# A change to a kernel

A Trainium2 kernel in raw Bass. Each change is traced through the code before it is run; then its result is given, and at the end why.

## The inputs

From the reference program:

~~~python
D_MODEL = 1024
BATCH = 1
SEQ = 1024
DEPTH = 1
EPS = 1e-6
CONV_DIM = 512
CONV_WIDTH = 31
NSA_HEADS = 8
NSA_KV_HEADS = 2
HEAD_DIM = 64
NSA_GROUP = NSA_HEADS // NSA_KV_HEADS
NSA_Q_DIM = NSA_HEADS * HEAD_DIM
NSA_KV_DIM = NSA_KV_HEADS * HEAD_DIM
CMP_LEN = 32
CMP_STRIDE = 16
CMP_HIDDEN = 128
SEL_BLOCK = 64
SEL_TOPK = 16
WINDOW = 512
Q_BLOCK = 128
FORCE_SCORE = 1e4
LRU_DIM = 512
LRU_HEADS = 8
LRU_BLOCK = LRU_DIM // LRU_HEADS
LRU_CONV_WIDTH = 4
LRU_C = 8.0
FFN_DIM = ((-(-8 * D_MODEL // 3)) + 255) // 256 * 256
IN_SIZES = [2 * CONV_DIM, NSA_Q_DIM, 6 * NSA_KV_DIM, 3 * NSA_HEADS, LRU_DIM, LRU_DIM]
IN_DIM = sum(IN_SIZES)
IN_SPLITS = [int(v) for v in np.cumsum(IN_SIZES)[:-1]]
N_BRANCH = 3
kernel_name = "hybrid_conv_nsa_rglru_adaln"
~~~

The reference program's inputs, by name, type and shape:

~~~text
x: float32 [1, 1024, 1024]
c: float32 [1, 1024]
w_mod: float32 [1, 1024, 6144]
b_mod: float32 [1, 6144]
norm_mix: float32 [1, 1024]
norm_ffn: float32 [1, 1024]
w_in: float32 [1, 1024, 3352]
conv_w_dw: float32 [1, 31, 512]
conv_b_dw: float32 [1, 512]
conv_ln_g: float32 [1, 512]
conv_ln_b: float32 [1, 512]
conv_w_out: float32 [1, 512, 1024]
nsa_pe_k: float32 [1, 32, 64]
nsa_w_ck1: float32 [1, 2048, 128]
nsa_w_ck2: float32 [1, 128, 64]
nsa_pe_v: float32 [1, 32, 64]
nsa_w_cv1: float32 [1, 2048, 128]
nsa_w_cv2: float32 [1, 128, 64]
nsa_w_out: float32 [1, 512, 1024]
lru_w_conv: float32 [1, 4, 512]
lru_b_conv: float32 [1, 512]
lru_w_a: float32 [1, 8, 64, 64]
lru_b_a: float32 [1, 512]
lru_w_x: float32 [1, 8, 64, 64]
lru_b_x: float32 [1, 512]
lru_lam: float32 [1, 512]
lru_w_out: float32 [1, 512, 1024]
w_merge: float32 [1, 1024, 3072]
b_merge: float32 [1, 3072]
w_out: float32 [1, 1024, 1024]
w_ffn_in: float32 [1, 1024, 5632]
w_ffn_out: float32 [1, 2816, 1024]
final_norm: float32 [1024]
~~~

## The kernel

This version passes the check below. Parts that the changes do not touch are left out, as marked.

~~~python
from contextlib import ExitStack
import numpy as np
import concourse.bass as bass
from concourse import mybir
F32 = mybir.dt.float32
F32R = mybir.dt.float32r
ALU = mybir.AluOpType
ACT = mybir.ActivationFunctionType
AX = mybir.AxisListType
P = 128
S = 1024
D = 1024
KT = D // P
TT = S // P
HW = 512
EPS = 1e-6
CONV = 512
CC = CONV // P
TAPS = 31
LTAPS = 4
HD = 64
HEADS = 8
CMP_LEN, CMP_STRIDE = 32, 16
NCMP = (S - CMP_LEN) // CMP_STRIDE + 1
# ... lines 25 to 28 left out
SLOPES = [2.0 ** (-8.0 * (h + 1) / HEADS) for h in range(HEADS)]
ROWS = {}
_n = 0
for _name, _len in (("b_mod", 48), ("norm_mix", 8), ("norm_ffn", 8), ("conv_b_dw", 4), ("conv_ln_g", 4),
                    ("conv_ln_b", 4), ("lru_b_conv", 4), ("lru_b_a", 4), ("lru_b_x", 4), ("lru_lam", 4),
                    ("b_merge", 24), ("c", 8)):
    ROWS[_name] = (_n, _len)
    _n += _len
NROWS = _n
LX, LG, QQ, KS_, KW_ = 0, 4, 8, 12, 13
KC_, VC_, VS_, VW_, GA_ = 0, 1, 2, 3, 4
NUX = 14
# ... lines 41 to 43 left out
def build(nc, t, out):
    ctx = ExitStack()
    with ctx:
        base = 16512
        def at(name, shape, dt, kb):
            return nc.alloc_sbuf_tensor_at(name, shape, dt, offset=base + int(kb * KB))
        def sem(name):
            return ctx.enter_context(nc.semaphore(name))
        PS = ctx.enter_context(nc.psum_tensor("PS", [P, 8, HW], F32))
        HH = at("HH", [P, KT, S], F32R, 0)
        HL = at("HL", [P, KT, S], F32R, 32)
        CV = at("CV", [P, CC + 1, S], F32, 64)
        UX = at("UX", [P, NUX, S], F32, 84)
# ... lines 57 to 60 left out
        WM = at("WM", [P, 4, 2 * D], F32, 116)
        ACC0 = at("ACC0", [P, 2 * D], F32, 196)
        HT = at("HT", [P, 2, HW], F32, 190)
        STK = at("STK", [P, 3, P], F32, 194)
        JUNK = at("JUNK", [P, D], F32, 64)
        MP = at("MP", [P, 2, D], F32, 178)
        ACC = at("ACC", [P, D], F32, 186)
# ... lines 68 to 77 left out
        VC = at("VC", [P, P], F32, 149)
        BC = at("BC", [P, TT, NCMP], F32, 149.5)
        BS = at("BS", [P, S], F32, 151.5)
        BW = at("BW", [P, WIN + P], F32, 155.5)
        PB = at("PB", [P, 2, 1728], F32, 178)
        QS = at("QS", [P, S], F32, 191.5)
        OT = at("OT", [P, 2, P], F32, 195.5)
        PT = at("PT", [P, 2, 4, P], F32, 196.5)
        SG = at("SG", [P, 2, HW], F32, 112)
        GM = at("GM", [P, S], F32, 80)
        WB = at("WB", [P, 2, CC, P], F32, 148)
        YT = at("YT", [P, HW], F32, 156)
        MA = at("MA", [P, 4, S], F32, 132)
        MB = at("MB", [P, 4, S], F32, 178)
        XR = at("XR", [P, S], F32, 152)
        RA = at("RA", [P, S], F32, 194)
        RI = at("RI", [P, S], F32, 198)
        SQ = at("SQ", [P, CC, HW], F32, 194)
        RS = at("RS", [P, 2, HW], F32, 152)
# ... lines 97 to 99 left out
        WOR = at("WOR", [P, 2, 4, HW], F32, 116)
        WOH = [at("WOH0", [P, KT, HW], F32R, 84), at("WOH1", [P, KT, HW], F32R, 132)]
        WOL = [at("WOL0", [P, KT, HW], F32R, 100), at("WOL1", [P, KT, HW], F32R, 180)]
        X1 = at("X1", [P, TT, D], F32, 148)
        XN = at("XN", [P, 4, D], F32, 64)
        HT2 = at("HT2", [P, 2, HW], F32, 80)
# ... lines 106 to 112 left out
        FH = at("FH", [P, 2, S], F32R, 140)
        FL = at("FL", [P, 2, S], F32R, 180)
        SA = at("SA", [P, 2, HW], F32, 188)
        FT = at("FT", [P, 2, HW], F32, 192)
        FNB = at("FNB", [P, D], F32, 64)
        CO = 204.0
        IDENT = at("IDENT", [P, P], F32, CO)
        ONES = at("ONES", [P, P], F32, CO + 0.5)
        COLS = at("COLS", [P, NROWS], F32, CO + 1.0)
        CW = at("CW", [P, CC, TAPS], F32, CO + 1.5)
        LCW = at("LCW", [P, CC, LTAPS], F32, CO + 2.0)
        MODC = at("MODC", [P, 48], F32, CO + 2.0625)
        SM = at("SM", [P, 128], F32, CO + 2.25)
        WAX = at("WAX", [P, 2, P], F32, CO + 2.78125)
        def sm(a, n):
            return SM[:, a:a + n]
        SSQ, RSTD, RTMP = sm(0, 8), sm(8, 8), sm(16, 8)
        GSC, GSH = sm(24, 8), sm(32, 8)
        SPT = [sm(40 + 4 * i, 4) for i in range(6)]
        SP8, NSP8 = sm(64, 4), sm(68, 4)
        ROWOK = sm(72, 1)
        CB = sm(73, 4)
        SLOPE, NSLOPE, QSC = sm(77, 2), sm(98, 2), sm(79, 1)
        NM = [sm(80, 3), sm(83, 3)]
# ... lines 137 to 139 left out
        def col(name, i=0, n=1):
            a = ROWS[name][0] + i
            return COLS[:, a:a + n]
# ... lines 143 to 166 left out
        att_q, att_qsc, att_sc, att_mx, att_ex, att_tg, att_ev, att_pg, att_oo = (
            sem("att_" + n) for n in ("q", "qsc", "sc", "mx", "ex", "tg", "ev", "pg", "oo"))
        att_step, gated, glu_done, conv_steps = sem("att_step"), sem("gated"), sem("glu_done"), sem("conv_steps")
# ... lines 170 to 172 left out
        ln_sum, ln_cent, ln_sq, ln_var, ln_rec, ln_rstd, ln_norm, y_conv_ready = (
            sem("ln_" + n) for n in ("sum", "cent", "sq", "var", "rec", "rstd", "norm", "y"))
        wb_loaded = [sem("wb_loaded0"), sem("wb_loaded1")]
        y_mm, y_used, sum_done, lru_step = sem("y_mm"), sem("y_used"), sem("sum_done"), sem("lru_step")
# ... lines 177 to 182 left out
        f_gate, f_prod, f_hi, f_lo = (sem("f_" + n) for n in ("gate", "prod", "hi", "lo"))
        o_mm, o_added = sem("o_mm"), sem("o_added")
        fn_loaded, rows_ready, out_stored = sem("fn_loaded"), sem("rows_ready"), sem("out_stored")
        def products(pe, bank, w, wl, slot, half, r, a=0, e=3 * KT):
            for n in range(a, e):
                wt, h = ((w, HH), (w, HL), (wl, HH))[n // KT]
                k = n % KT
                last = pe.matmul(PS[:, bank, :], wt[:, slot, k, :], h[:, k, half * HW:(half + 1) * HW],
# ... lines 191 to 193 left out
        def gate(eng, s, value):
            eng.wait_ge(s, value)
            eng.sem_inc(gated, 1)
        class Chain:
            def __init__(c, eng, s, base=0):
                c.eng, c.s, c.base, c.n = eng, s, base, 0
            def link(c, ins):
                c.n += 1
                ins.then_inc(c.s, 1)
                c.eng.wait_ge(c.s, c.base + c.n)
        STEPS = [(qi, g) for qi in reversed(range(TT)) for g in range(2)]
        NST = len(STEPS)
        def tiles(qi):
            lo = max(0, qi - WIN // P)
            return [(0, k, P * k) for k in range(qi + 1)] + \
                   [(1, k, S + P * (k - lo)) for k in range(lo, qi + 1)] + [(2, 0, S + WIN + P)]
# ... lines 210 to 212 left out
        for u in range(NST):
            GI.append(list(range(ng, ng + NGR[u])))
            TI.append(list(range(nt, nt + NGR[u])))
            ng, nt = ng + NGR[u], nt + NGR[u]
            if u % 2 == 0 and u:
                OI[u - 1] = nt
                nt += 1
# ... lines 220 to 230 stand in the diff
        w_mod = t["w_mod"][0].rearrange("(k p) n -> k p n", p=P)
        x_t = t["x"][0].rearrange("(t p) d -> p t d", p=P)
        KV = 2 * CONV + HEADS * HD
        LCOL = KV + 6 * P + 3 * HEADS
        CHUNKS = [(KV, KC_), (KV + P, VC_), (KV + 3 * P, VS_), (KV + 5 * P, VW_), (KV + 6 * P, GA_), (KV + 2 * P, KS_),
                  (KV + 4 * P, KW_)] + [(None, QQ + j) for j in range(4)]
# ... lines 237 to 240 left out
        def _(sp):
            for name, (a, n) in ROWS.items():
                src = t[name] if name == "c" else t[name][0:1, :]
                sp.dma_start(STK[a:a + n, 0, :], src.rearrange("a (r p) -> (a r) p", p=P)).then_inc(stack_loaded, 16)
            for c in range(CC):
                sp.dma_start(STK[TAPS * c:TAPS * (c + 1), 1, :], t["conv_w_dw"][0, :, c * P:(c + 1) * P]).then_inc(stack_loaded, 16)
# ... lines 247 to 253 left out
            def load_first(i):
# ... lines 255 to 257 left out
                if c0 is None:
                    for g in range(2):
                        a = 2 * CONV + g * 4 * HD + (u - QQ) * HD
# ... lines 261 to 284 left out
            with sp.Fori(0, 4) as j:
                for q, c0 in enumerate((0, CONV, LCOL, LCOL + CONV)):
                    sp.wait_ge(r1.lo, LOOPED * j + FIRST + q)
                    sp.dma_start(WR[:], w_in[:, :, bass.ds(j * P + c0, P)]).then_inc(r1.loaded[0], 16)
# ... lines 289 to 291 left out
            def load_gate_chunk(br, c, s_):
                gate(sp, r1.lo, 2 * c + (8 * br + s_ + 27))
                sp.dma_start(WR[:], wm[:, :, bass.ds(c * P + (s_ * 4 * P + (1, 2, 0)[br] * D), P)]).then_inc(r1.loaded[0], 16)
            def load_output_chunk(br, c, s_, first=False):
                if not first:
                    gate(sp, y_mm, 2 * c + (8 * br + s_ - 1))
                cols = bass.ds(c * P + s_ * 4 * P, P)
                if br == 0:
                    for g in range(2):
                        sp.dma_start(WB[g * HD:(g + 1) * HD, s_], wg[g, :, :, cols]).then_inc(wb_loaded[s_], 16)
                else:
                    sp.dma_start(WB[:, s_], wy[br][:, :, cols]).then_inc(wb_loaded[s_], 16)
            def load_merge(br, c):
                for s_ in range(2):
                    load_gate_chunk(br, c, s_)
                    load_output_chunk(br, c, s_)
            def load_wax(c, first=False):
# ... lines 309 to 312 left out
                for a, w in enumerate((t["lru_w_a"], t["lru_w_x"])):
                    for i in range(2):
                        src = w[0, bass.ds(2 * c + i, 1)].rearrange("a i j -> (a i) j")
                        sp.dma_start(WAX[i * HD:(i + 1) * HD, a, i * HD:(i + 1) * HD], src).then_inc(wax_loaded, 16)
# ... lines 317 to 331 left out
            def load_wo(q):
                sp.dma_start(WOR[:, q % 2], wo[:, 4 * (q % 2):4 * (q % 2) + 4, (q // 2) * HW:(q // 2 + 1) * HW]).then_inc(wo_loaded[q % 2], 16)
# ... lines 334 to 347 left out
            def load_ffn(m, first):
                for q in range(4):
                    if not (first and q < 2):
                        gate(sp, r3.lo, 4 * m + q - 1)
                    sp.dma_start(WR3[:, q % 2], wfi[:, :, bass.ds((2 * m + q // 2) * P + (q % 2) * FFN, P)]).then_inc(r3.loaded[q % 2], 16)
                    if q == 1:
# ... lines 354 to 357 left out
                        sp.dma_start(WFR[:], wfo[bass.ds(m, 1), :, :, :].rearrange("a p f n -> p (a f) n")).then_inc(wf_loaded, 16)
# ... lines 359 to 369 left out
        def _(pool):
# ... lines 371 to 374 left out
            for g in range(2):
                pool.memset(SLOPE[:, g:g + 1], SLOPES[4 * g]).then_inc(const_set, 1)
                pool.memset(NSLOPE[:, g:g + 1], -SLOPES[4 * g]).then_inc(const_set, 1)
            for g in range(2):
                pool.wait_ge(const_set, 6 + g)
                pool.memset(QSC[g * HD:(g + 1) * HD, :], HD ** -0.5 / SLOPES[4 * g]).then_inc(const_set, 1)
# ... lines 381 to 408 left out
            def scale(m):
                pool.wait_ge(wf_loaded, 16 * m + 16)
                pool.tensor_tensor(WFR[:], WFR[:], G2B[:].unsqueeze(1).to_broadcast([P, 2, D]), ALU.mult).then_inc(wf_scaled, 1)
# ... lines 412 to 432 left out
        def _(act):
            def stats(src, f, half, junk, waits):
                for i in range(4 * half, 4 * half + 4):
# ... lines 436 to 438 left out
                    act.activation(junk[:], src[:, i, :], ACT.Square, accum_out=SSQ[:, i:i + 1]).then_inc(f.square, 1)
                act.wait_ge(f.recip, half + 1)
                act.activation(RSTD[:, 4 * half:4 * half + 4], RTMP[:, 4 * half:4 * half + 4], ACT.Sqrt).then_inc(f.rstd, 1)
            def form(f, half, scale, shift, ht):
                for b in range(8 * half, 8 * half + 8):
# ... lines 444 to 447 left out
                    act.activation(ht[:, b % 2, :], PS[:, 4 + b % 4, :], ACT.Identity,
                                   bias=shift[:, k:k + 1], scale=scale[:, k:k + 1]).then_inc(f.plain, 1)
# ... lines 450 to 454 left out
            def hi(i, slot, loaded):
                act.wait_ge(r1.loaded[0], loaded)
                act.activation(WH[:, slot], WR[:], ACT.Copy).then_inc(r1.hi, 1)
            def put(i, dst, bank, func=ACT.Copy):
                for half in range(2):
                    act.wait_ge(r1.mm, 2 * i + 1 + half)
                    act.activation(dst[:, half * HW:(half + 1) * HW], PS[:, bank + half, :], func).then_inc(r1.out, 1)
# ... lines 462 to 464 left out
            def hidden(a):
                act.wait_ge(cmp_mm, a + 1)
                ch.link(act.activation(CB[:, a:a + 1], PS[:, 7, 0:1], ACT.Copy))
# ... lines 468 to 478 left out
            for i in range(FIRST):
                put(i, UX[:, CHUNKS[i][1], :], 2 * (i % 2))
                hi(i + 2, i % 2, LANDS[i + 2] if i + 2 < FIRST else 16 * (i + 3) + EXTRA)
                if i == 5:
                    for b in range(4):
                        act.wait_ge(vt_turned, b + 1)
                        act.activation(V[:, 4 * (b % 2):4 * (b % 2) + 4, b // 2, :], PS[:, 4 + b, :].rearrange("p (t f) -> p t f", t=4),
                                       ACT.Copy).then_inc(v_ready, 1)
# ... lines 487 to 489 left out
                    act.activation(gates[:, :, 0:2], logits[:, :, 1:3], ACT.Sigmoid).then_inc(v_ready, 1)
                    act.activation(gates[:, :, 2:3], logits[:, :, 0:1], ACT.Sigmoid).then_inc(v_ready, 1)
# ... lines 492 to 494 left out
                if i == 7:
                    act.wait_ge(cmp2_mm, 1)
                    act.activation(KC[:, 0:NCMP], PS[:, 5, 0:NCMP], ACT.Copy).then_inc(kvc_ready, 1)
# ... lines 498 to 501 left out
            act.activation(VC[0:NCMP, :], PS[0:NCMP, 5, 0:P], ACT.Copy).then_inc(kvc_ready, 1)
            act.wait_ge(r1.out, 2 * FIRST)
            act.wait_ge(const_set, 10)
            act.activation(QS[:], UX[:, QQ, :], ACT.Copy, scale=QSC).then_inc(att_q, 1)
            act.wait_ge(att_q, 1)
            with act.Fori(0, 4) as j:
                def exps(u):
                    qi, g = STEPS[u]
                    b, K, Kw = u % 2, P * (qi + 1), P * (min(qi, WIN // P) + 1)
                    act.wait_ge(att_mx, NST * j + u + 1)
                    for n, (a, e) in enumerate(((0, K), (S, S + Kw), (S + WIN + P, S + WIN + P + NCMP))):
                        act.activation(PB[:, b, a:e], PB[:, b, a:e], ACT.Exp, bias=NM[b][:, n:n + 1], scale=SLOPE[:, g:g + 1],
                                       accum_out=DEN[b][:, n:n + 1]).then_inc(att_ex, 1)
                def evac(u):
                    qi, g = STEPS[u]
                    n = len(tiles(qi))
                    for k in range(NGR[u]):
# ... lines 519 to 522 left out
                        act.activation(PT[:, GI[u][k] % 2, 0:m, :], PS[:, 4 + TI[u][k] % 2, 0:m * P].rearrange("p (a b) -> p a b", b=P),
                                       ACT.Copy).then_inc(att_ev, 1)
                def put_o(u):
                    qi = STEPS[u][0]
                    gate(act, att_tg, nt * j + OI[u] + 1)
                    act.activation(UX[:, bass.ds(j + QQ, 1), qi * P:(qi + 1) * P], PS[:, 4 + OI[u] % 2, 0:P], ACT.Copy).then_inc(att_ev, 1)
                def put_half(h):
                    q, half = h // 2, h % 2
                    if q == 1 and half == 0:
                        act.wait_ge(glu_done, 2 * j + 1)
                    if q == 3 and half == 0:
                        act.wait_ge(glu_done, 2 * j + 3)
                    cols = slice(half * HW, (half + 1) * HW)
                    dst = (CV[:, bass.ds(j + 1, 1), cols], SG[:, half, :], UX[:, bass.ds(j + LX, 1), cols], UX[:, bass.ds(j + LG, 1), cols])[q]
                    gate(act, r1.mm, 8 * j + (2 * FIRST + h + 1))
# ... lines 538 to 559 stand in the diff
                name_at = (1, 2, 0)[br] * KT + 4 * s_ + ROWS["b_merge"][0]
                bias = COLS[:, bass.ds(c + name_at, 1)]
                for half in range(2):
                    if not first:
                        act.wait_ge(y_used, 2 * e + half - 1)
                    gate(act, r1.mm, 2 * e + (54 + half + 1))
                    act.activation(GM[:, half * HW:(half + 1) * HW], PS[:, 2 * ((27 + s_) % 2) + half, :], ACT.Sigmoid,
                                   bias=bias).then_inc(r1.out, 1)
                if not (br == 2 and isinstance(c, int) and c == 3):
                    hi(None, (27 + s_) % 2, 16 * e + (16 * 30 + EXTRA))
            act.wait_ge(lam_abs, 1)
            act.activation(SPT[2], SPT[1], ACT.Exp, scale=-1.0).then_inc(lam_exp, 1)
            def lru(c, first=False):
                sig(0, c, 0, first)
                gate(act, lru_r, c + 1)
                ba, bx = ROWS["lru_b_a"][0], ROWS["lru_b_x"][0]
                act.activation(RA[:], PS[:, 6:8, :], ACT.Sigmoid, bias=COLS[:, bass.ds(c + ba, 1)]).then_inc(lru_rr, 1)
                gate(act, lru_i, c + 1)
                act.activation(RI[:], PS[:, 6:8, :], ACT.Sigmoid, bias=COLS[:, bass.ds(c + bx, 1)]).then_inc(lru_ab, 1)
                x0 = UX[:, bass.ds(c + LX, 1), :]
                act.activation(x0, RA[:], ACT.Tanh, scale=SP8[:, bass.ds(c, 1)]).then_inc(lru_ab, 1)
                gate(act, lru_ab, 3 * c + 2)
                act.activation(RA[:], RA[:], ACT.Exp, scale=NSP8[:, bass.ds(c, 1)]).then_inc(lru_ab, 1)
                lg = UX[:, bass.ds(c + LG, 1), :]
                act.activation(lg, lg, ACT.Gelu_apprx_tanh).then_inc(lru_gelu, 1)
                gate(act, lru_v, c + 1)
                act.activation(x0, x0, ACT.Sqrt).then_inc(lru_sq, 1)
                sig(0, c, 1)
            act.wait_ge(lru_x, 1)
            lru(0, True)
            with act.Fori(1, 4) as c:
                lru(c)
            sig(1, 0, 0)
            for half in range(2):
                cols = slice(half * HW, (half + 1) * HW)
                act.wait_ge(ln_cent, half + 1)
                if half:
                    act.wait_ge(ln_var, 1)
                act.activation(SQ[:], CV[:, 0:CC, cols], ACT.Square).then_inc(ln_sq, 1)
            sig(1, 0, 1)
            for half in range(2):
                act.wait_ge(ln_rec, half + 1)
                act.activation(RS[:, half, :], RS[:, half, :], ACT.Sqrt).then_inc(ln_rstd, 1)
            with act.Fori(1, 4) as c:
                sig(1, c, 0)
                sig(1, c, 1)
            for c in range(CC):
                act.wait_ge(ln_norm, 2)
                act.activation(CV[:, c, :], CV[:, c, :], ACT.Silu, bias=col("conv_ln_b", c),
                               scale=col("conv_ln_g", c)).then_inc(y_conv_ready, 1)
            def wo_hi_part(q):
                act.wait_ge(wo_scaled, q + 1)
                act.activation(WOH[q // 2][:, 4 * (q % 2):4 * (q % 2) + 4, :], WOR[:, q % 2], ACT.Copy).then_inc(wo_hi, 1)
# ... lines 613 to 616 left out
            with act.Fori(1, 3) as c:
                sig(2, c, 0)
                sig(2, c, 1)
            for s_ in range(2):
                sig(2, 3, s_)
            act.wait_ge(y_mm, 24)
            act.wait_ge(sum_done, 32)
            for k in range(KT):
                m = (MA, MB)[k // 4][:, k % 4, :]
                act.activation(HH[:, k, :], m, ACT.Copy).then_inc(m_hi, 1)
# ... lines 627 to 629 left out
            def ffn_hi(slot, loaded, mm=None):
# ... lines 631 to 633 left out
                act.activation(WH3[:, slot], WR3[:, slot], ACT.Copy).then_inc(r3.hi, 1)
# ... lines 635 to 640 left out
            def ffn(m, first, last):
                for fi in range(2):
                    for half in range(2):
                        act.wait_ge(r3.mm, 8 * m + 4 * fi + half + 1)
                        if not (first and fi == 0):
# ... lines 646 to 651 left out
                    if not first:
                        act.wait_ge(o_mm, 16 * m)
                    act.activation(FH[:, fi, :], FT[:].rearrange("p a b -> p (a b)"), ACT.Copy).then_inc(f_hi, 1)
                    if fi == 0:
                        act.wait_ge(wf_scaled, m + 1)
                        act.activation(WFH[:], WFR[:], ACT.Copy).then_inc(wf_hi, 1)
            ffn(0, True, False)
            with act.Fori(1, FP - 1) as m:
# ... lines 660 to 664 left out
        def _(pe):
            pe.wait_ge(stack_loaded, 16 * (len(ROWS) + 2 * CC))
            pe.wait_ge(const_set, 9)
            pe.transpose(PS[:, 0, 0:NROWS], STK[0:NROWS, 0, :], IDENT[0:NROWS, 0:NROWS])
            pe.transpose(PS[:, 1, 0:CC * TAPS], STK[0:CC * TAPS, 1, :], IDENT[0:CC * TAPS, 0:CC * TAPS])
            pe.transpose(PS[:, 2, 0:CC * LTAPS], STK[0:CC * LTAPS, 2, :], IDENT[0:CC * LTAPS, 0:CC * LTAPS]).then_inc(stack_t, 1)
            def turn(src, f, half, at0, blocks=range(KT)):
# ... lines 672 to 711 left out
            for i in range(FIRST):
# ... lines 713 to 725 left out
                if i == 5:
# ... lines 727 to 735 left out
                    for tok in range(TT):
                        last = pe.transpose(PS[:, 4, tok * n:(tok + 1) * n], UX[0:n, GA_, tok * P:(tok + 1) * P], IDENT[0:n, 0:n])
# ... lines 738 to 749 left out
            with pe.Fori(0, 4) as j:
                def scores(u):
                    qi, g = STEPS[u]
                    rows = slice(g * HD, (g + 1) * HD)
                    q = QS[rows, qi * P:(qi + 1) * P]
                    K, Kw = P * (qi + 1), P * (min(qi, WIN // P) + 1)
                    if u:
                        pe.wait_ge(att_mx, NST * j + u)
                    for b, (a, e) in enumerate(((0, min(K, HW)), (HW, K))):
                        if e > a:
                            pe.matmul(PS[:, b, 0:e - a], q, UX[rows, KS_, a:e], start=True, stop=True)
                    for b, (a, e) in enumerate(((K - Kw, K - Kw + min(Kw, HW)), (K - Kw + HW, K))):
                        if e > a:
                            pe.matmul(PS[:, 2 + b, 0:e - a], q, UX[rows, KW_, a:e], start=True, stop=True)
                    pe.matmul(PS[:, 3, P:P + NCMP], q, KC[rows, 0:NCMP], start=True, stop=True).then_inc(att_sc, 1)
                def beside(h, a, e):
                    q, half = h // 2, h % 2
                    if a == 0:
                        pe.wait_ge(r1.out, 8 * j + (2 * FIRST + h))
                        pe.wait_ge(r1.lo, LOOPED * j + (FIRST + q + 1))
                    products(pe, 7, WH, WL, (FIRST + q) % 2, half, r1, a, e)
                def turn_p(u, k):
                    qi, g = STEPS[u]
                    if TI[u][k] >= 2:
                        gate(pe, att_ev, nt * j + TI[u][k] - 1)
                    for i, (br, kt, a) in enumerate(tiles(qi)[4 * k:4 * k + 4]):
                        m = NCMP if br == 2 else P
                        last = pe.transpose(PS[0:m, 4 + TI[u][k] % 2, i * P:(i + 1) * P], PB[:, u % 2, a:a + m], IDENT[:])
                    last.then_inc(att_tg, 1)
                def turn_o(u):
                    pe.wait_ge(att_ev, nt * j + OI[u] - 1)
                    pe.wait_ge(att_oo, NST * j + u + 1)
                    pe.transpose(PS[:, 4 + OI[u] % 2, 0:P], OT[:, STEPS[u][0] % 2, :], IDENT[:]).then_inc(att_tg, 1)
                def pv(u, k):
                    qi, g = STEPS[u]
                    pe.wait_ge(att_ev, nt * j + TI[u][k] + 1)
                    if u and k == 0:
                        pe.wait_ge(att_oo, NST * j + u)
                    ts = tiles(qi)
                    for n in range(4 * k, min(4 * k + 4, len(ts))):
                        br, kt, a = ts[n]
                        m = NCMP if br == 2 else P
                        v = VC[0:m, g * HD:(g + 1) * HD] if br == 2 else V[:, kt, br, g * HD:(g + 1) * HD]
                        last = pe.matmul(PS[:, 6, br * HD:(br + 1) * HD], PT[0:m, GI[u][k] % 2, n - 4 * k, :], v,
                                         start=(n == 0 or ts[n - 1][0] != br), stop=(n + 1 == len(ts) or ts[n + 1][0] != br))
                    last.then_inc(att_pg, 1)
                pe.wait_ge(att_q, j + 1)
                scores(0)
                beside(0, 0, 3 * KT)
                for u in range(NST):
                    h, a, e = BESIDE[u]
                    mid = (a + e) // 2
                    if u < NST - 1:
                        scores(u + 1)
                    beside(h, a, mid)
                    pe.wait_ge(att_ex, 3 * NST * j + 3 * u + 3)
                    turn_p(u, 0)
                    if NGR[u] > 1:
                        turn_p(u, 1)
                    beside(h, mid, e)
                    for k in range(NGR[u]):
                        pv(u, k)
                        if k + 2 < NGR[u]:
# ... lines 813 to 819 stand in the diff
            Y = [[UX[:, QQ + k, :] for k in range(CC)], [UX[:, LG + k, :] for k in range(CC)], [CV[:, k, :] for k in range(CC)]]
            def merge(br, c, s_, between=None, first=False):
                e = 2 * c + (8 * br + s_)
                slot = (27 + s_) % 2
                pe.wait_ge(r1.lo, e + 28)
                pe.wait_ge(r1.out, 2 * e + 52)
# ... lines 826 to 829 left out
                pe.wait_ge(wb_loaded[s_], (32 * c + 32, 16 * c + 144, 16 * c + 208)[br])
                if not first:
                    pe.wait_ge(y_used, 2 * e)
                for half in range(2):
                    for k in range(CC):
                        last = pe.matmul(PS[:, 4 + half, :], WB[:, s_, k, :], Y[br][k][:, half * HW:(half + 1) * HW],
                                         start=(k == 0), stop=(k == CC - 1))
                last.then_inc(y_mm, 1)
            def lru_products(a, c):
                for half in range(2):
                    last = pe.matmul(PS[:, 6 + half, :], WAX[:, a, :], XR[:, half * HW:(half + 1) * HW], start=True, stop=True)
                last.then_inc((lru_r, lru_i)[a], 1)
            def lru(c, first=False):
                def r_part():
                    pe.wait_ge(wax_loaded, 64 * c + 64)
                    pe.wait_ge(lru_x, c + 1)
                    if not first:
                        pe.wait_ge(lru_ab, 3 * c)
                    lru_products(0, c)
                merge(0, c, 0, r_part, first)
                pe.wait_ge(lru_rr, c + 1)
                lru_products(1, c)
                merge(0, c, 1)
            lru(0, True)
            with pe.Fori(1, 4) as c:
# ... lines 855 to 860 stand in the diff
                    last.then_inc(ln_sum, 1)
            def ln_vars(half):
                pe.wait_ge(ln_sq, half + 1)
                for c in range(CC):
                    last = pe.matmul(PS[:, 6 + half, :], ONES[:], SQ[:, c, :], start=(c == 0), stop=(c == CC - 1))
                last.then_inc(ln_var, 1)
            pe.wait_ge(y_lru_ready, CC)
# ... lines 868 to 871 left out
            with pe.Fori(1, 4) as c:
# ... lines 873 to 882 left out
            pe.wait_ge(y_conv_ready, CC)
            with pe.Fori(0, 4) as c:
# ... lines 885 to 908 left out
            def out_mm(m):
                pe.wait_ge(f_lo, 2 * m + 2)
                pe.wait_ge(wf_lo, m + 1)
                for tok in range(TT):
                    rows = slice(tok * P, (tok + 1) * P)
                    for nh in range(2):
# ... lines 915 to 918 left out
                        for h, w in ((FH, WFH), (FH, WFL), (FL, WFH)):
                            for fi in range(2):
                                last = pe.matmul(PS[:, 4 + i % 4, :], h[:, fi, rows], w[:, fi, nh * HW:(nh + 1) * HW],
# ... lines 922 to 924 left out
            def ffn(m, first):
                for q in range(4):
                    pe.wait_ge(r3.lo, 4 * m + q + 1)
                    if not (first and q < 2):
# ... lines 929 to 931 left out
                    if q == 1 and not first:
# ... lines 933 to 935 left out
            with pe.Fori(1, FP) as m:
# ... lines 937 to 939 left out
        def _(dve):
# ... lines 941 to 948 left out
            def mod0(k):
                dve.wait_ge(wm_loaded[k % 4], 16 * (k // 4 + 1))
                if k == 0:
                    ins = dve.tensor_scalar(ACC0[:], WM[:, 0, :], ccol[:, 0:1], None, ALU.mult)
                else:
                    dve.wait_ge(wm_used, k)
                    ins = dve.scalar_tensor_tensor(ACC0[:], WM[:, k % 4, :], ccol[:, k:k + 1], ACC0[:], ALU.mult, ALU.add)
                ins.then_inc(wm_used, 1)
            def rstd(f, half):
                a = slice(4 * half, 4 * half + 4)
                dve.wait_ge(f.square, 4 * half + 4)
                link(dve.tensor_scalar(RTMP[:, a], SSQ[:, a], 1.0 / D, EPS, ALU.mult, ALU.add))
                dve.reciprocal(RTMP[:, a], RTMP[:, a]).then_inc(f.recip, 1)
                dve.wait_ge(f.rstd, half + 1)
            def split(f, half0, ht):
                for b in range(8 * half0, 8 * half0 + 8):
                    half, k = b // KT, b % KT
                    cols = slice(half * HW, (half + 1) * HW)
                    dve.wait_ge(f.plain, b + 1)
                    dve.tensor_copy(HH[:, k, cols], ht[:, b % 2, :]).then_inc(f.hi, 1)
                    dve.wait_ge(f.hi, b + 1)
                    dve.tensor_tensor(HL[:, k, cols], ht[:, b % 2, :], HH[:, k, cols].bitcast(F32), ALU.subtract).then_inc(f.ready, 1)
# ... lines 971 to 981 left out
            link(dve.tensor_tensor(MODC[:, 0:16], PS[:, 3, 0:16], col("b_mod", 0, 16), ALU.add))
            dve.tensor_copy(GSH, MODC[:, 0:8]).then_inc(mod_ready, 1)
            dve.scalar_tensor_tensor(GSC, MODC[:, 8:16], 1.0, col("norm_mix", 0, 8), ALU.add, ALU.mult).then_inc(mod_ready, 1)
            split(f1, 0, HT)
            split(f1, 1, HT)
            def mod(m):
                for k in range(KT):
                    dve.wait_ge(mp_loaded[k % 2], 64 * m + 16 * (k // 2 + 1))
                    if k == 0:
                        if m:
                            dve.wait_ge(mod_mm, m)
                        ins = dve.tensor_scalar(ACC[:], MP[:, 0, :], ccol[:, 0:1], None, ALU.mult)
                    else:
                        dve.wait_ge(mp_used, KT * m + k)
                        ins = dve.scalar_tensor_tensor(ACC[:], MP[:, k % 2, :], ccol[:, k:k + 1], ACC[:], ALU.mult, ALU.add)
                    ins.then_inc(mp_used, 1)
            def modc(m):
                dve.wait_ge(mod_mm, m + 1)
                dve.tensor_tensor(MODC[:, 8 * m + 16:8 * m + 24], PS[:, 4, 0:8], col("b_mod", 8 * m + 16, 8), ALU.add).then_inc(modc_done, 1)
            def stage(a):
# ... lines 1002 to 1006 left out
                for g in range(2):
                    rows = slice(g * HD, (g + 1) * HD)
                    src = UX[rows, KC_ + a, :].rearrange("p (c l o) -> p o l c", o=2, l=nl // 2)
                    for o, dst in ((g, ST2[rows, g]), (1 - g, ST[rows])):
                        for h in range(2):
                            ls = slice(h * nl // 2, (h + 1) * nl // 2)
                            ins = dve.tensor_copy(dst[:, ls, :], src[:, o, :, h:h + NCMP])
                        ins.then_inc(st_ready, 1)
# ... lines 1015 to 1019 left out
            stage(0)
            mod(3)
            modc(3)
            lam = col("lru_lam", 0, 4)
            link(dve.tensor_scalar(SPT[0], lam, -1.0, None, ALU.mult))
            dve.tensor_tensor(SPT[1], lam, SPT[0], ALU.max).then_inc(lam_abs, 1)
# ... lines 1026 to 1032 stand in the diff
                    b, K, Kw = u % 2, P * (qi + 1), P * (min(qi, WIN // P) + 1)
                    if u >= 2:
                        dve.wait_ge(att_tg, nt * j + TI[u - 2][-1] + 1)
                    gate(dve, att_sc, NST * j + u + 1)
                    flat = PS[:].rearrange("p b n -> p (b n)")
                    for n, (o, s_, bias) in enumerate((
                            (PB[:, b, 0:K], flat[:, 0:K], BS[:, S - K:S]),
                            (PB[:, b, S:S + Kw], flat[:, 2 * HW:2 * HW + Kw], BW[:, WIN + P - Kw:WIN + P]),
                            (PB[:, b, S + WIN + P:S + WIN + P + NCMP], PS[:, 3, P:P + NCMP], BC[:, qi, :]))):
                        ins = dve.tensor_tensor_reduce(o, s_, bias, 1.0, -3e38, ALU.add, ALU.max, NM[b][:, n:n + 1])
                    ch.link(ins)
                    dve.tensor_scalar(NM[b], NM[b], NSLOPE[:, g:g + 1], None, ALU.mult).then_inc(att_mx, 1)
                def outputs(u):
                    qi, g = STEPS[u]
                    r = RR[u % 2]
                    dve.wait_ge(att_ex, 3 * NST * j + 3 * u + 3)
                    ch.link(dve.reciprocal(r, DEN[u % 2]))
                    ch.link(dve.tensor_tensor(r, r, GT[:, qi, bass.ds(3 * j + 12 * g, 3)], ALU.mult))
# ... lines 1051 to 1056 left out
                    ch.link(dve.tensor_scalar(o, PS[:, 6, 0:HD], r[:, 0:1], None, ALU.mult))
                    ch.link(dve.scalar_tensor_tensor(o, PS[:, 6, HD:2 * HD], r[:, 1:2], o, ALU.mult, ALU.add))
                    dve.scalar_tensor_tensor(o, PS[:, 6, 2 * HD:3 * HD], r[:, 2:3], o, ALU.mult, ALU.add).then_inc(att_oo, 1)
                def glu():
                    for half in range(2):
                        v = CV[:, bass.ds(j + 1, 1), half * HW:(half + 1) * HW]
# ... lines 1063 to 1094 stand in the diff
            link(dve.reciprocal(z, z))
            link(dve.tensor_tensor(z, z, e, ALU.mult))
            link(dve.tensor_tensor(z2, z, z, ALU.mult))
            link(dve.tensor_scalar(p, z2, 1.0 / 19, None, ALU.mult))
            for n in range(17, 1, -2):
                link(dve.scalar_tensor_tensor(p, p, 1.0 / n, z2, ALU.add, ALU.mult))
            link(dve.scalar_tensor_tensor(p, p, 1.0, z, ALU.add, ALU.mult))
            link(dve.tensor_scalar(z, SPT[0], 0.0, None, ALU.max))
            link(dve.scalar_tensor_tensor(p, p, 2.0, z, ALU.mult, ALU.add))
            dve.tensor_scalar(NSP8, p, -8.0, None, ALU.mult)
            link(dve.tensor_scalar(SP8, p, 8.0, None, ALU.mult))
            def add_branch(br, c, s_):
                e = 2 * c + (8 * br + s_)
                for half in range(2):
                    cols = slice(half * HW, (half + 1) * HW)
                    dst = (MA, MB)[s_][:, bass.ds(c, 1), cols]
                    ps = PS[:, 4 + half:5 + half, :]
                    dve.wait_ge(r1.out, 2 * e + (54 + half + 1))
                    dve.wait_ge(y_mm, e + 1)
                    if br == 0:
                        dve.tensor_tensor(dst, GM[:, cols].unsqueeze(1), ps, ALU.mult).then_inc(y_used, 1)
                    else:
                        dve.tensor_tensor(YT[:].unsqueeze(1), GM[:, cols].unsqueeze(1), ps, ALU.mult).then_inc(y_used, 1)
                        dve.wait_ge(y_used, 2 * e + half + 1)
                        ins = dve.tensor_tensor(dst, dst, YT[:].unsqueeze(1), ALU.add)
                        ins.then_inc(sum_done, 1)
                        dve.wait_ge(sum_done, 2 * e + (half + 1 - 16))
            N_LRU = 8
            def lru(c):
                ch = Chain(dve, lru_step, N_LRU * c)
                x0 = UX[:, bass.ds(c + LX, 1), :]
                xr, ri, ra = XR[:].unsqueeze(1), RI[:].unsqueeze(1), RA[:].unsqueeze(1)
                lb = ROWS["lru_b_conv"][0]
                def w(n):
                    return LCW[:, bass.ds(c, 1), n].rearrange("p a -> p a")
                ch.link(dve.tensor_scalar(xr, x0, w(3), COLS[:, bass.ds(c + lb, 1)], ALU.mult, ALU.add))
                for sh in range(1, LTAPS):
                    ins = dve.scalar_tensor_tensor(xr[:, :, sh:S], x0[:, :, 0:S - sh], w(3 - sh), xr[:, :, sh:S], ALU.mult, ALU.add)
                    if sh < LTAPS - 1:
                        ch.link(ins)
                    else:
                        ins.then_inc(lru_x, 1)
                        dve.wait_ge(lru_x, c + 1)
                add_branch(0, c, 0)
                dve.wait_ge(lru_ab, 3 * c + 3)
                ch.link(dve.tensor_tensor(RI[:], RI[:], XR[:], ALU.mult))
                ch.link(dve.tensor_tensor(XR[:], RA[:], RA[:], ALU.mult))
                dve.scalar_tensor_tensor(x0, xr, 1.0, x0, ALU.add, ALU.mult).then_inc(lru_v, 1)
                dve.wait_ge(lru_sq, c + 1)
                ch.link(dve.tensor_tensor(ri, ri, x0, ALU.mult))
                ch.link(dve.tensor_tensor_scan(XR[:], RA[:], RI[:], 0.0, ALU.mult, ALU.add))
                lg = UX[:, bass.ds(c + LG, 1), :]
                dve.wait_ge(lru_gelu, c + 1)
                ch.link(dve.tensor_tensor(lg, lg, xr, ALU.mult))
# ... lines 1149 to 1156 stand in the diff
                cols = slice(half * HW, (half + 1) * HW)
                dve.wait_ge(ln_sum, half + 1)
                dve.scalar_tensor_tensor(CV[:, 0:CC, cols], over_c(PS[:, 6 + half, :]), -1.0 / CONV, CV[:, 0:CC, cols],
                                         ALU.mult, ALU.add).then_inc(ln_cent, 1)
            add_branch(1, 0, 0)
            add_branch(1, 0, 1)
            for half in range(2):
                dve.wait_ge(ln_var, half + 1)
                link(dve.tensor_scalar(RS[:, half, :], PS[:, 6 + half, :], 1.0 / CONV, EPS, ALU.mult, ALU.add))
                dve.reciprocal(RS[:, half, :], RS[:, half, :]).then_inc(ln_rec, 1)
            for half in range(2):
                cols = slice(half * HW, (half + 1) * HW)
                dve.wait_ge(ln_rstd, half + 1)
                dve.tensor_tensor(CV[:, 0:CC, cols], CV[:, 0:CC, cols], over_c(RS[:, half, :]), ALU.mult).then_inc(ln_norm, 1)
            with dve.Fori(1, 4) as c:
# ... lines 1172 to 1182 left out
            link(dve.scalar_tensor_tensor(GSC2, MODC[:, 32:40], 1.0, col("norm_ffn", 0, 8), ALU.add, ALU.mult))
            def scale_wo(q):
                dve.wait_ge(wo_loaded[q % 2], 16 * (q // 2) + 16)
                g = G1B[:, (q // 2) * HW:(q // 2 + 1) * HW].unsqueeze(1).to_broadcast([P, 4, HW])
# ... lines 1187 to 1198 left out
            with dve.Fori(1, 4) as c:
# ... lines 1200 to 1208 left out
            def add_out(i):
                tok, cols = i % TT, slice((i // TT) * HW, (i // TT + 1) * HW)
                dve.wait_ge(wo_mm, i + 1)
                dve.wait_ge(x1_loaded[tok // 2], 16)
                dve.tensor_tensor(X1[:, tok, cols], X1[:, tok, cols], PS[:, i % 4, :], ALU.add).then_inc(x1_done, 1)
# ... lines 1214 to 1227 left out
            def product(m, fi, first):
                for half in range(2):
                    dve.wait_ge(f_gate, 4 * m + 2 * fi + half + 1)
                    dve.wait_ge(r3.mm, 8 * m + 4 * fi + 3 + half)
                    if not (first and fi == 0):
                        dve.wait_ge(f_lo, 2 * m + fi)
                    dve.tensor_tensor(FT[:, half, :], SA[:, half, :], PS[:, 2 + half, :], ALU.mult).then_inc(f_prod, 1)
            def add_ffn(m):
                for i in range(16):
                    tok, cols = i // 2, slice((i % 2) * HW, (i % 2 + 1) * HW)
                    dve.wait_ge(o_mm, 16 * m + i + 1)
                    dve.tensor_tensor(X1[:, tok, cols], X1[:, tok, cols], PS[:, 4 + i % 4, :], ALU.add).then_inc(o_added, 1)
# ... lines 1240 to 1269 left out
~~~

## The check

Each version is built for the chip and then run in the instruction-level simulator with its race detector on. The run must end, and the outputs must be finite and agree with the reference within bounds. A version can fail by a data race, a semaphore race, a deadlock, NaN or inf, wrong values, a read of memory that it has not written, or a refusal by the build. The simulator fills memory that was never written with NaN and refuses most reads of bytes that still belong to an earlier tile.

## Change 1, to the kernel above

~~~diff
--- before.py
+++ after.py
@@ -220,11 +220,14 @@
         OI[NST - 1] = nt
         nt += 1
         assert ng % 2 == 0 and nt % 2 == 0
-        BESIDE = [(1 + u // 2, 12 * (u % 2), 12 * (u % 2) + 12) for u in range(12)] + [(7, 6 * v, 6 * v + 6) for v in range(4)]
+        BESIDE = [(1 + u // 3, 8 * (u % 3), 8 * (u % 3) + 8) for u in range(6)] + \
+                 [(3 + v // 2, 12 * (v % 2), 12 * (v % 2) + 12) for v in range(8)] + [(7, 0, 6), (7, 6, 12)]
+        TAIL = ((12, 18), (18, 24))
         ENDS = {u: h for u, (h, a, e) in enumerate(BESIDE) if e == 3 * KT}
+        GLU_AT = 9
         LINKS = 5 * NST + 2 + 2
-        TAPS_AT = {u: n for u, n in zip(range(7, NST), (4, 4, 4, 4, 3, 3, 3, 3, 3))}
-        assert sum(TAPS_AT.values()) == TAPS
+        NEAR = 2 * (NST - GLU_AT - 1)
+        FAR_AT = [(u * (TAPS - NEAR) // (GLU_AT + 1) + NEAR, (u + 1) * (TAPS - NEAR) // (GLU_AT + 1) + NEAR) for u in range(GLU_AT + 1)]
         for h in range(HEADS):
             assert SLOPES[h] == 2.0 ** round(np.log2(SLOPES[h]))
         w_in = t["w_in"][0].rearrange("(k p) n -> p k n", p=P)
@@ -538,22 +541,25 @@
                     act.activation(dst, PS[:, 7, :], ACT.Sigmoid if q == 1 else ACT.Copy).then_inc(r1.out, 1)
                     if half:
                         hi(None, (FIRST + q) % 2, 64 * j + (16 * (FIRST + q + 3) + EXTRA))
+                def next_queries():
+                    act.activation(QSC, QSC, ACT.Copy, scale=SLOPES[0] / SLOPES[1]).then_inc(att_qsc, 1)
+                    act.wait_ge(att_sc, NST * j + NST)
+                    gate(act, att_qsc, j + 1)
+                    act.activation(QS[:], UX[:, bass.ds(j + QQ + 1, 1), :], ACT.Copy, scale=QSC).then_inc(att_q, 1)
                 put_half(0)
                 exps(0)
                 for u in range(NST):
-                    if u and u - 1 in ENDS:
+                    if u - 1 in ENDS:
                         put_half(ENDS[u - 1])
+                    if u == NST - 1:
+                        next_queries()
                     evac(u)
                     if u - 1 in OI:
                         put_o(u - 1)
                     if u < NST - 1:
                         exps(u + 1)
+                put_o(NST - 1)
                 put_half(7)
-                put_o(NST - 1)
-                act.activation(QSC, QSC, ACT.Copy, scale=SLOPES[0] / SLOPES[1]).then_inc(att_qsc, 1)
-                act.wait_ge(att_sc, NST * j + NST)
-                gate(act, att_qsc, j + 1)
-                act.activation(QS[:], UX[:, bass.ds(j + QQ + 1, 1), :], ACT.Copy, scale=QSC).then_inc(att_q, 1)
                 act.wait_ge(att_q, j + 2)
             def sig(br, c, s_, first=False):
                 e = 2 * c + (8 * br + s_)
@@ -813,7 +819,9 @@
                             turn_p(u, k + 2)
                     if u - 1 in OI:
                         turn_o(u - 1)
+                beside(7, *TAIL[0])
                 turn_o(NST - 1)
+                beside(7, *TAIL[1])
                 pe.wait_ge(att_mx, NST * j + NST)
                 pe.wait_ge(att_ev, nt * j + nt)
                 pe.wait_ge(att_oo, NST * j + NST)
@@ -855,6 +863,7 @@
                 lru(c)
             def ln_sums():
                 pe.wait_ge(lru_ab, 12)
+                pe.wait_ge(conv_steps, CC * TAPS)
                 for half in range(2):
                     for c in range(CC):
                         last = pe.matmul(PS[:, 6 + half, :], ONES[:], CV[:, c, half * HW:(half + 1) * HW], start=(c == 0), stop=(c == CC - 1))
@@ -1026,7 +1035,17 @@
             stage(1)
             dve.sem_inc(glu_done, 1)
             dve.wait_ge(table_made, 7)
-            with dve.Fori(0, 4) as j:
+            def tap(c, shift, first=False):
+                w = CW[:, bass.ds(c, 1), TAPS - 1 - shift].rearrange("p a -> p a")
+                res, src = CV[:, bass.ds(c, 1), shift:S], CV[:, bass.ds(c + 1, 1), 0:S - shift]
+                if not first:
+                    dve.wait_ge(conv_steps, TAPS * c + shift)
+                if shift == 0:
+                    ins = dve.tensor_scalar(res, src, w, COLS[:, bass.ds(c + ROWS["conv_b_dw"][0], 1)], ALU.mult, ALU.add)
+                else:
+                    ins = dve.scalar_tensor_tensor(res, src, w, res, ALU.mult, ALU.add)
+                ins.then_inc(conv_steps, 1)
+            def pair(j, first):
                 ch = Chain(dve, att_step, LINKS * j)
                 def maxima(u):
                     qi, g = STEPS[u]
@@ -1063,32 +1082,26 @@
                         dve.wait_ge(r1.out, 8 * j + (2 * FIRST + 3 + half))
                         dve.tensor_tensor(v, v, SG[:, half, :].unsqueeze(1), ALU.mult).then_inc(glu_done, 1)
                     dve.wait_ge(glu_done, 2 * j + 3)
-                def taps(a, e):
-                    cb = ROWS["conv_b_dw"][0]
-                    for shift in range(a, e):
-                        w = CW[:, bass.ds(j, 1), TAPS - 1 - shift].rearrange("p a -> p a")
-                        res, src = CV[:, bass.ds(j, 1), shift:S], CV[:, bass.ds(j + 1, 1), 0:S - shift]
-                        if shift == 0:
-                            ins = dve.tensor_scalar(res, src, w, COLS[:, bass.ds(j + cb, 1)], ALU.mult, ALU.add)
-                        else:
-                            dve.wait_ge(conv_steps, TAPS * j + shift)
-                            ins = dve.scalar_tensor_tensor(res, src, w, res, ALU.mult, ALU.add)
-                        ins.then_inc(conv_steps, 1)
                 maxima(0)
-                done = 0
                 for u in range(NST):
                     if u < NST - 1:
                         maxima(u + 1)
-                    if u == 6:
+                    if u <= GLU_AT and not first:
+                        for shift in range(*FAR_AT[u]):
+                            tap(j - 1, shift)
+                    if u == GLU_AT:
                         glu()
-                    if u in TAPS_AT:
-                        taps(done, done + TAPS_AT[u])
-                        done += TAPS_AT[u]
+                    if u > GLU_AT:
+                        for shift in range(2 * (u - GLU_AT - 1), 2 * (u - GLU_AT)):
+                            tap(j, shift, first and shift == 0)
                     outputs(u)
-                dve.wait_ge(conv_steps, TAPS * j + TAPS)
+                dve.wait_ge(conv_steps, TAPS * j + NEAR)
                 ch.link(dve.tensor_scalar(SLOPE, SLOPE, SLOPES[1] / SLOPES[0], None, ALU.mult))
                 ch.link(dve.tensor_scalar(NSLOPE, NSLOPE, SLOPES[1] / SLOPES[0], None, ALU.mult))
                 assert ch.n == LINKS
+            pair(0, True)
+            with dve.Fori(1, 4) as j:
+                pair(j, False)
             dve.wait_ge(lam_exp, 1)
             e, z, z2, p = SPT[2], SPT[3], SPT[4], SPT[5]
             link(dve.tensor_scalar(z, e, 2.0, None, ALU.add))
@@ -1149,8 +1162,14 @@
                 dve.sem_inc(y_lru_ready, 1)
                 add_branch(0, c, 1)
                 assert ch.n == N_LRU
-            with dve.Fori(0, 4) as c:
+            lru(0)
+            for shift in range(NEAR, NEAR + 10):
+                tap(CC - 1, shift)
+            with dve.Fori(1, 4) as c:
                 lru(c)
+            for shift in range(NEAR + 10, TAPS):
+                tap(CC - 1, shift)
+            dve.wait_ge(conv_steps, CC * TAPS)
             def over_c(ap):
                 return ap.unsqueeze(1).to_broadcast([P, CC, HW])
             for half in range(2):
~~~

### Trace

1. Hunks in order.
 - Plan: `BESIDE` is respread over 16 steps, with new `TAIL`, `GLU_AT = 9`, `NEAR` and `FAR_AT`; `TAPS_AT` goes.
 - Act: `next_queries` (QSC, QS, att_qsc, att_q) moves before `evac(15)`; `put_o(15)` now precedes `put_half(7)`.
 - PE: bank 7 products 12..24 of half 7 surround `turn_o(15)`.
 - PE: `ln_sums` gains a wait on `conv_steps`.
 - DVE: `tap` and `pair` replace the loop body; the far taps of channel j-1 run in pair j, and pair 0 is peeled.
 - DVE: `lru(0)` is peeled; the far taps of channel 3 go after `lru(0)` and after `lru(3)`.

2. Does the product plan cover each half once? Steps 0..2 give h=1 as 0-8, 8-16, 16-24, and steps 3..5 give h=2. Steps 6..13 give h=3..6 in twelves. Steps 14, 15 and the two tails give h=7 in sixes. `ENDS` is {2:1, 5:2, 7:3, 9:4, 11:5, 13:6}. Act puts h=6 at u=14, before the PE needs it at `beside(7, 0, 3)`. Half 7 is put by the explicit call. The coverage is complete.

3. Can `next_queries` overwrite QS too early, or block? It waits `att_sc >= NST*j + NST`, raised by `scores(15)`, which the PE issues at u=14. That needs `maxima(14)` and nothing later from Act. The Trainium skill (TensorE) says matmuls complete in program order, so all 16 score groups have read QS. QSC is scaled only after the previous `att_q` wait, and `gate(act, att_qsc, j + 1)` orders its use. For j=3 the source index is 12, a read of KS that the old code also made.

4. Bank 7 after the reorder: formerly the PE's `att_ev >= nt*j + nt` implied that `put_half(7)` was done; now `put_o(15)` comes first. Inside the loop, `beside(0, ...)` waits `r1.out` at 8(j+1)+2·FIRST, which counts half 7. After the loop, with 11 chunks, FIRST = 11 and r1.out ends at 22+32 = 54, while `merge(0,0,0)` waits only 52. `lru_products(0, 0)` writes banks 6 and 7 after `lru_x >= 1`. DVE raises `lru_x` only after `dve.wait_ge(lam_exp, 1)`, and Act issues that exponential after `put_half(7)`, on a queue the skill calls strict FIFO. This closes through lam_exp.

5. Does `turn_o(15)` deadlock with the tails? Neither tail starts with a == 0, so neither waits. `turn_o(15)` needs `evac(15)` and `outputs(15)`. `put_o(15)` needs only that transpose, and `put_half(7)` needs the second tail, issued next. No cycle is found.

6. Tap arithmetic: NEAR = 2·(16-9-1) = 12. `FAR_AT[0]` = (12, 13), `FAR_AT[5]` = (21, 23), `FAR_AT[9]` = (29, 31). Near steps u=10..15 cover 0..11. `tap(j, 0)` at u=10 overwrites CV[j], the source of channel j-1, after waiting `conv_steps >= 31*j`, so its last far tap is complete. For j=1, `put_half(0)` writes CV[2] while the far taps read CV[1] and write CV[0]; these are disjoint.

7. GLU: half 3 finishes on the PE at u=7 and is put by Act at u=8. DVE runs `glu()` at u=9, waiting on r1.out. Act's h=6 waits `glu_done >= 2*j + 3` at u=14, after that. The next pair's SG write waits `2*j + 1`. The order holds.

8. Channel 3: `pair(3)` ends with `conv_steps >= 31*3 + 12`, so shifts 12..30 are still open. They read `CV[:, bass.ds(c + 1, 1), 0:S - shift]`, that is CV[4]. CV starts at 64 KB with five rows of 4 KB, so CV[4] occupies 80..84 KB. Does anything else own those bytes by then? `GM = at("GM", [P, S], F32, 80)` covers exactly 80..84 KB.

9. Who writes GM, and when? Act's `lru(0, True)` begins with `sig(0, 0, 0, True)`, which writes sigmoid gates into both halves of GM. `sig(0, 0, 1)` writes them again. DVE's `lru(0)` waits for both in `add_branch` before finishing. So `tap(3, 12)` certainly reads gates in place of the channel-3 GLU output. The old code finished all 31 taps before `outputs(15)` in its last trip; the wait `conv_steps >= TAPS * j + TAPS` that guarded this was reduced to NEAR.

10. Is the next GM write ordered with these taps? After `add_branch(0, 0, 1)`, y_used is 4, and DVE then starts taps 12..21. Act's `sig(0, 1, 0)` has e=2: its halves wait y_used 3 and 4, both already met, then r1.mm 59 and 60. No printed wait on Act names `conv_steps`. The r1.mm counts come from PE gate products in `merge(0, 1, 0)`. Those lie in left-out lines, as does the position of `r_part`, whose `lru_x >= 2` would follow the taps. If the callback runs after the gate products, as its name `between` suggests, Act's write and DVE's reads of 80..84 KB are unordered.

11. The same question at the end: after `lru(3)`, taps 22..30 read CV[4], while Act goes straight to `sig(1, 0, 0)` with e=8. That waits y_used 15 and 16, reached by `add_branch(0, 3, 1)`, and the gate products. The new `conv_steps` wait sits in `ln_sums`, protecting the sums over CV[0..3] and not GM. Where the unprinted lines call it is not shown. This is a second place where the write of GM can meet a tap's read.

12. Forecast: stale-by-alias data reaches channel 3 on every schedule, so a pass is very unlikely. The values stay finite. With the race detector on, the unordered pair of Act writing GM and DVE reading CV[4] should be met first. Wrong values are the runner-up, if the unseen PE order happens to serialize them.

Verdict before the run: it fails with a data race (chance of passing: 4 in 100).

### Result

The version read memory that it had not written, or went out of bounds.

~~~text
RuntimeError: Attempt to read data for sbuf tensor CV_51 (id: 8) accessed memory that's potentially conflicting with
  - GM_83 (line 49, 
~~~

## Trying a fix

Steps 8, 9 and 11 found it. CV_51 and GM_83 are `CV` and `GM`; line 49, where the message is cut, is the allocation inside `at`. All 19 far taps of channel 3 must finish before `lru(0)` raises `lru_x`, which Act awaits before writing `GM`.

~~~diff
--- before.py
+++ after.py
@@ -1163,12 +1163,10 @@
                 add_branch(0, c, 1)
                 assert ch.n == N_LRU
+            for shift in range(NEAR, TAPS):
+                tap(CC - 1, shift)
+            dve.wait_ge(conv_steps, CC * TAPS)
             lru(0)
-            for shift in range(NEAR, NEAR + 10):
-                tap(CC - 1, shift)
             with dve.Fori(1, 4) as c:
                 lru(c)
-            for shift in range(NEAR + 10, TAPS):
-                tap(CC - 1, shift)
-            dve.wait_ge(conv_steps, CC * TAPS)
             def over_c(ap):
                 return ap.unsqueeze(1).to_broadcast([P, CC, HW])
~~~

Shifts 12 to 30 bring `conv_steps` to 124 before `lru(0)` can raise `lru_x`; Act's `act.wait_ge(lru_x, 1)` then orders every write of `GM` after the last read of `CV[4]`. The taps wait only on `conv_steps`, so no cycle appears. No space or count changes. The remaining risk is a fault later in the run that this one hid, such as bank 7 after the reordered `put_half(7)`, which the `lam_exp` chain appears to cover. Chance of passing: 88 in 100.

The patched version passed the check.

The pass confirms that finishing the taps before `lru_x` removes the refused read; it tests neither the moved `put_half(7)` nor the wait in `ln_sums` alone, and the patched version was not run on a chip. The patch cures the fault, but gives up the spread of channel 3's far taps around the `lru` calls. "must finish before `lru(0)` raises `lru_x`" is too strong: gates kept off row 4 until the taps are done would serve too. The bank 7 example of "a fault later in the run" is misplaced: `lru(0)` waits for `lru_ab` to reach 3, which needs both `lru_products` calls of channel 0, so the first reuse of bank 7 came before the refused read.

## Why change 1 failed

The deciding rule is the check's own: most reads of bytes owned by another tile are refused, however well the two accesses are ordered. Before the change, all 31 taps of channel 3 came before `outputs(15)`, ahead of any write of `GM`. A chip would be harmed too (not run): the taps would convolve sigmoid gates in place of the GLU output, whatever the schedule.

The trace in hindsight. Steps 8 and 9 reach the cause; step 12 ranks it wrongly. It says "the unordered pair of Act writing GM and DVE reading CV[4] should be met first", although step 9 had the read of replaced bytes as certain. It assumed that such a read would only give wrong values, and listed those as the runner-up. The check refuses the read itself, likely at the first deferred tap, `tap(CC - 1, 12)`. That read is ordered after the first gate writes by `add_branch`, so no race is needed; the race of step 10 needs the later `sig(0, 1, 0)`.

The numbers of steps 2, 6, 10 and 11 recount correctly. The possible races of steps 10 and 11 are gone in the patched version, where DVE waits for `conv_steps` to reach 124 before it raises `lru_x`, and Act waits for `lru_x` before its first `sig`.

To carry over. When reads of a buffer are moved later past another phase, compare its byte range with every buffer that phase writes under another name. If an ordered write to those bytes comes first, forecast the refused read, ahead of any race that depends on the schedule.
